# A change to a kernel

A Trainium2 kernel in Tile. Each change is traced through the code before it is run; then its result is given, and at the end why.

## The inputs

From the reference program:

~~~python
D_MODEL = 1024
BATCH = 1
SEQ = 1024
DEPTH = 2
DEC_BATCH = 8
DEC_SEQ = 4
PAST_LEN = 4096
PAGE_SIZE = 128
N_AB = (DEPTH + 1) // 2
N_C = DEPTH // 2
GLA_HEADS = 4
GLA_DK = 64
GLA_DV = 128
GLA_RANK = 16
GLA_TAU = 16.0
GLA_CHUNK = 64
MLA_HEADS = 8
MLA_Q_LORA = 256
MLA_KV_LORA = 256
MLA_NOPE = 64
MLA_ROPE = 32
MLA_V = 64
MLA_SCALE = (MLA_NOPE + MLA_ROPE) ** -0.5
ROPE_THETA = 10000.0
Q_BLOCK = 128
CONV_W = 31
D_FF = 4 * D_MODEL
EPS = 1e-6
GLA_QK_W = GLA_HEADS * GLA_DK
GLA_V_W = GLA_HEADS * GLA_DV
MLA_OUT_W = MLA_HEADS * MLA_V
D_MIX_OUT = GLA_V_W + MLA_OUT_W
SPLIT_POINTS = (GLA_QK_W,
                2 * GLA_QK_W,
                2 * GLA_QK_W + GLA_V_W,
                2 * GLA_QK_W + GLA_V_W + GLA_RANK,
                2 * GLA_QK_W + 2 * GLA_V_W + GLA_RANK,
                2 * GLA_QK_W + 2 * GLA_V_W + GLA_RANK + MLA_Q_LORA)
D_IN = SPLIT_POINTS[-1] + MLA_KV_LORA + MLA_ROPE
kernel_name = 'hybrid_gla_mla_conformer_decode_step'
~~~

The reference program's inputs, by name, type and shape:

~~~text
x_prompt: float32 [1, 1024, 1024]
x_sample: float32 [8, 4, 1024]
cache_kv: float32 [1, 320, 128, 256]
cache_kr: float32 [1, 320, 128, 32]
state_gla: float32 [1, 8, 4, 64, 128]
state_conv: float32 [1, 8, 30, 1024]
page_table: int32 [8, 32]
norm_mix: float32 [2, 1024]
norm_mlp: float32 [2, 1024]
norm_final: float32 [1024]
w_in: float32 [1, 1024, 2096]
w_gate_a2: float32 [1, 16, 256]
b_gate_a: float32 [1, 256]
gla_norm: float32 [1, 128]
mla_q_norm: float32 [1, 256]
mla_kv_norm: float32 [1, 256]
w_uq: float32 [1, 256, 768]
w_ukv: float32 [1, 256, 1024]
w_out_ab: float32 [1, 1024, 1024]
w_pw1: float32 [1, 1024, 2048]
b_pw1: float32 [1, 2048]
w_dw: float32 [1, 31, 1024]
b_dw: float32 [1, 1024]
conv_ln_g: float32 [1, 1024]
conv_ln_b: float32 [1, 1024]
w_pw2: float32 [1, 1024, 1024]
b_pw2: float32 [1, 1024]
w_up: float32 [2, 1024, 4096]
w_down: float32 [2, 4096, 1024]
~~~

## The kernel

This version passes the check below. Parts that the changes do not touch are left out, as marked.

~~~python
import numpy as np
from contextlib import ExitStack
import concourse.bass as bass
import concourse.tile as tile
from concourse import mybir
F32 = mybir.dt.float32
F32R = mybir.dt.float32r
BF = mybir.dt.bfloat16
I32 = mybir.dt.int32
AF = mybir.ActivationFunctionType
OP = mybir.AluOpType
AX = mybir.AxisListType
D = 1024
KD = D // 128
SEQ = 1024
NB = 8
TS = 4
NS = NB * TS
T = SEQ + NS
CH = 352
NCH = T // CH
# ... lines 22 to 31 left out
CW = 31
# ... lines 33 to 38 left out
def consts():
# ... lines 40 to 57 left out
    pos = np.concatenate([np.arange(SEQ), PAST + np.tile(np.arange(TS), NB)]).astype(np.float32)
    inv = np.power(np.float32(10000.0), -np.arange(0, ROPE, 2, dtype=np.float32) / np.float32(ROPE))
    ang = pos[:, None] * inv[None, :].astype(np.float32)
    ang = np.concatenate([ang, ang], axis=-1).T
    r = np.ones((128, T), np.float32)
# ... lines 63 to 65 left out
UNITS = ([("akr",)] + [("in", 128, c) for c in (0, 128, 256, 384)] + [("in", 256, c, i) for c in (512, 768) for i in range(2)] +
         [("in", 128, c) for c in range(1040, 2064, 128)] + [("out", 128, c) for c in range(0, D, 128)] +
         [("up%d" % l, 128, c) for l in range(2) for c in range(0, DFF, 128)] +
         [("down%d" % l, 256, c, b) for l in range(2) for b in range(8) for c in range(0, D, 256)] +
         [("p1", 128, c) for c in range(0, 2 * D, 128)] + [("p2", 128, c) for c in range(0, D, 128)])
UNIT = {u: i for i, u in enumerate(UNITS)}
def layout(inputs):
# ... lines 73 to 85 left out
    d["w_ukT"] = d["w_uk"].T
# ... lines 87 to 91 left out
    for l in range(2):
        src["up%d" % l], src["down%d" % l] = inputs["w_up"][l], inputs["w_down"][l]
# ... lines 94 to 102 left out
OUTS = {"y": (128, KD, T), "kv": (128, 2, T), "kr": (ROPE, T), "gla_prompt": (1, 1, 4, 64, 128),
        "gla_sample": (1, 8, 4, 64, 128), "conv_prompt": (128, KD, CW - 1), "conv_sample": (128, KD, NB, CW - 1)}
def result(o):
# ... lines 106 to 108 left out
    y, kv, kr = rows(o["y"]), rows(o["kv"]), np.ascontiguousarray(o["kr"].T)
    return (y[NS:].reshape(1, SEQ, D), y[:NS].reshape(NB, TS, D), kv[:SEQ].reshape(1, 1, SEQ, LAT),
            kr[:SEQ].reshape(1, 1, SEQ, ROPE), o["gla_prompt"], rows(o["conv_prompt"]).reshape(1, 1, CW - 1, D),
            kv[SEQ:].reshape(1, NB, TS, LAT), kr[SEQ:].reshape(1, NB, TS, ROPE), o["gla_sample"],
            rows(o["conv_sample"]).reshape(1, NB, CW - 1, D))
def program(tc, A):
    with ExitStack() as ctx:
        _program(ctx, tc, A)
def _program(ctx, tc, A):
# ... lines 118 to 137 left out
    sb = ctx.enter_context(tc.tile_pool(name="sb", bufs=1))
# ... lines 139 to 143 left out
    def TY(cols=1, n="y"):
        return sb.tile([128, cols], F32, name=nm(n), tag="y", bufs=24)
# ... lines 146 to 156 left out
                setattr(self, tag, tagged(p, tag, *size) if size else p)
            for tag, (bufs, banks) in psum.items():
                setattr(self, tag, tagged(q, tag, bufs, 512 * banks))
        def close(self):
            self.cm.close()
    def mm(o, l, r, start=True, stop=True):
        pe.matmul(o, lhsT=l, rhs=r, start=start, stop=stop)
    def f(ap):
        return ap.bitcast(F32)
    flip = [0]
    def evac(out, in_):
        flip[0] ^= 1
        if flip[0]:
            act.copy(out, in_)
        else:
            dve.tensor_copy(out, in_)
    ident = sb.tile([128, 128], F32, name="ident")
    ones = sb.tile([128, 128], F32, name="ones")
    dve.memset(ones, 1.0)
    act.copy(TY(), ones[:, 0:1])
    par = sb.tile([128, P_DW], F32, name="par")
    parh = sb.tile([128, P_DW], F32, name="parh")
    sp.dma_start(par, A["par"][:, :P_DW])
    def tr(out, in_, k=128, p0=0):
        pe.transpose(out, in_, ident[p0:p0 + k, p0:p0 + k])
    toks = [(i * 128, 128) for i in range(8)] + [(SEQ, NS)]
    chunks = [(c * CH, CH) for c in range(NCH)]
    ABC = (0, 1, 2)
    def cs_(c):
        return slice(c * CH, c * CH + CH)
    def rsqrt_ops(ss, div, np_, n, tmp, res=None):
        h, t = (tmp(n, n="rs")[:np_, :n] for _ in range(2))
        y = (res or tmp)(n, n="ry")[:np_, :n]
        yield y
        yield dve.tensor_scalar(h, ss, 1.0 / div, EPS, op0=OP.mult, op1=OP.add)
        yield dve.tensor_scalar(t.bitcast(I32), h.bitcast(I32), 1, None, op0=OP.logical_shift_right)
        yield dve.tensor_scalar(y.bitcast(I32), t.bitcast(I32), -1.0, float(0x5f3759df), op0=OP.mult, op1=OP.add)
        yield dve.tensor_scalar(h, h, -0.5, None, op0=OP.mult)
        for _ in range(3):
            yield dve.tensor_tensor(t, y, y, OP.mult)
            yield dve.tensor_tensor(t, t, h, OP.mult)
            yield dve.scalar_tensor_tensor(y, t, 1.5, y, op0=OP.add, op1=OP.mult)
    def rsqrt(*a):
        return list(rsqrt_ops(*a))[0]
    def pinned(o, l, r, start=True, stop=True):
        tc.keep_in_program_order(pe.matmul(o, lhsT=l, rhs=r, start=start, stop=stop))
    def spread(y, n, ps, prod=mm):
        w, hb = n // 4, 512 if prod is pinned else n // 2
        p = ps()
        for g in range(4):
            o = hb * (g // 2) + w * (g % 2)
            prod(p[:, o:o + w], ident[:, 32 * g:32 * g + 1].to_broadcast([128, 128]), y)
        return p
    def rstd(x, n, div, tmp, ps, prod=mm, res=None):
        w = n // 4
        p = ps()
        for g in range(4):
            prod(p[32 * g:32 * g + 32, :w], ones[:, :32], x[:, g * w:g * w + w])
        return spread(rsqrt(p[:, :w], div, 128, w, tmp, res), n, ps, prod)
    class Weights:
        def __init__(self):
# ... lines 218 to 223 stand in the diff
            return range(i, i + len(us))
        def load(self, upto):
            while self.ir < min(upto, len(self.units)):
                r = self.tile(1024, n="wr")
                sp.dma_start(r, A["w"][UNIT[self.units[self.ir]]])
                if self.units[self.ir] == ("akr",):
                    v = r.rearrange("p (k m) -> p k m", m=128)[:, :, 96:112]
                    dve.tensor_scalar(v, v, -1.0, None, op0=OP.mult)
                self.raw[self.ir] = r
                self.ir += 1
        def split(self, upto):
            self.load(upto)
# ... lines 236 to 254 stand in the diff
        for i, k in enumerate(ks):
            for j, (a, b) in enumerate(((0, 0), (1, 0), (0, 1))):
                mm(out, wsel(a, k), xs[b][k][:, c0:c0 + n],
                   start=i == 0 and j == 0, stop=i == len(ks) - 1 and j == 2)
    def wsel(hl, w=128, off=0):
        return lambda part, k: hl[part][:, k * w + off:k * w + off + 128]
    gmix = [par[:, P_MIX + 8 * l:P_MIX + 8 * l + 8] for l in range(2)]
    gmlp = [par[:, P_MLP + 8 * l:P_MLP + 8 * l + 8] for l in range(2)]
    BGQ, credit = [], [0.0]
    def pump(us):
        credit[0] += us
        while BGQ and BGQ[0][0] <= credit[0]:
            cost, fn = BGQ.pop(0)
            credit[0] -= cost
            if callable(fn):
                pinned_(fn)()
        if not BGQ:
            credit[0] = 0.0
    def flush(c):
        if c in [x[1] for x in BGQ]:
            while BGQ[0][1] is not c:
                fn = BGQ.pop(0)[1]
                if callable(fn):
                    pinned_(fn)()
            BGQ.pop(0)
    chains, done, busy = {}, {}, dict(pe=0.0, dve=0.0, act=0.0, pool=0.0)
    def stage(chain, name, fn, subs, deps=()):
        chains.setdefault(chain, []).append((name, fn, subs, deps))
    def emit_next(wait):
        best = None
        for c, q in chains.items():
            if q and all(d in done for d in q[0][3]):
                ready = max([0.0] + [done[d] for d in q[0][3]])
                if wait or ready <= busy["pe"] + (PE_SLACK if q[0][2][0][0] == "pe" else OTHER_SLACK):
                    if best is None or ready < best[0]:
                        best = ready, c
        if best is None:
            return False
        t, c = best
        name, fn, subs, _ = chains[c].pop(0)
        for e, cost in subs:
            if e in busy:
                busy[e] = t = max(t, busy[e]) + cost
                t += 0.15
            else:
                t += cost
        done[name] = t
        pinned_(fn)()
        return True
    def beat(pe_us, **other):
        busy["pe"] += pe_us
        for e, us in other.items():
            busy[e] = max(busy[e], busy["pe"]) + us
        while emit_next(False):
            pass
    def finish(names):
        while any(n not in done for n in names):
            if not emit_next(True):
                raise ValueError
            busy["pe"] = max(busy["pe"], min(busy["pe"] + 1.0, max(done.values())))
    keep_cm = ExitStack()
    keep = keep_cm.enter_context(tc.tile_pool(name="keep", bufs=1, reuse_waits="tile"))
    TK = tagged(keep, "k", 7, T)
# ... lines 318 to 321 left out
    idx = keep.tile([128, NB, NU], I32, name="idx")
    identb, maskb = keep.tile([128, 128], BF, name="identb"), keep.tile([128, 128], BF, name="maskb")
    kr = keep.tile([128, T], F32, name="kr")
    cnew = keep.tile([128, LAT], F32, name="cnew")
    ph = Phase("A", dict(T=(30, T), vs=(2, 256), s=(5, CH), rs=(2, 3 * CH // 4), ry=(3, CH // 4), yl=(1, 3 * CH // 4), E=(2, 832), rq=(2, 1152), ek=(2, 256),
                         ak=(2, 384), jk=(2, 128), S=(2, 128), ss=(2, 16), acc=(3, CH), sb=()), dict(b=(2, 1), g=(6, 1)))
    TT, SM, PS, PG = ph.T, ph.s, ph.b, ph.g
    W.tile = TT
    R = ph.sb.tile([128, T], F32, name="R")
    lvf = ph.sb.tile([128, O_NM - O_LV], F32, name="lvf")
    lvm = lvf.bitcast(I32)
    vbm = bcst[:, O_VB - O_NM:O_VB - O_NM + NB]
    rtok = ph.sb.tile([128, 9], F32, name="rtok")
    def tables():
        mkf, pt = SM(128, n="mkf"), SM(NB * NPG, I32, n="pt")
        nc.scalar.dma_start(mkf, A["const"][:, O_MM:O_MM + 128])
        nc.scalar.dma_start(pt, A["page_table"].rearrange("b u -> (b u)")[None, :].to_broadcast([128, NB * NPG]))
        pool.tensor_copy(identb, ident)
        pool.tensor_copy(maskb, mkf)
        for s in range(4):
            r = slice(32 * s, 32 * s + 32)
            dve.tensor_scalar(idx[r], pt[r].rearrange("p (b u s) -> p b u s", b=NB, s=4)[:, :, :, s], 32.0,
                              iota[r], op0=OP.mult, op1=OP.add)
    st = {}
    IT = 1.0 / 16.0
    X = [[TT(T, F32R, n="xh") for k in range(KD)], [TT(T, F32R, n="xl") for k in range(KD)]]
    raw = {}
    def load_x(c):
        raw[c] = []
        for k0, n in ((0, 3), (3, 3), (6, 2)):
            r = TT(n="xr")
            sp.dma_start(r[:, :n * CH].rearrange("p (k t) -> p k t", k=n), A["x"][:, k0:k0 + n, cs_(c)])
            raw[c] += [r[:, i * CH:i * CH + CH] for i in range(n)]
    def prep(c, *beside):
# ... lines 356 to 358 left out
        for k in range(KD):
            hi, lo, g = X[0][k][:, cs_(c)], X[1][k][:, cs_(c)], gmix[0][:, k:k + 1]
            x = raw[c][k]
            act.activation(hi, x, AF.Copy, scale=g)
            dve.scalar_tensor_tensor(lo, x, g, f(hi), op0=OP.mult, op1=OP.subtract)
# ... lines 364 to 372 left out
        raw.pop(c)
    def factor(c):
        p, w = st.pop(("ss", c)), CH // 4
        ops = rsqrt_ops(p[:, :w], float(D), 128, w, ph.rs, ph.ry)
        y = next(ops)
        yield from ops
        yield act.copy(R[:, cs_(c)], spread(y, CH, PG)[:, :CH])
# ... lines 380 to 385 left out
    def unit(us, ev, **other):
        hl = []
        def chunk(c):
            c0, n = chunks[c]
            p = PS()
            prod(p[:, :n], wsel(hl[0]), X, c0, n)
            ev(p[:, :n], c0, n, c)
            beat(24 * 0.15, **(other or dict(dve=0.45)))
        return [(us if c == 0 else [], lambda *h, c=c: (hl.extend(h), chunk(c))) for c in ABC]
# ... lines 395 to 406 left out
    def gate_setup():
        w2 = st["w2"] = ph.E(256, n="w2")
        pool.memset(w2, 0.0)
        nc.gpsimd.dma_start(w2[:16], A["w_gate_a2"][0])
# ... lines 411 to 413 left out
        pool.memset(rst[:, SEQ:].rearrange("p (c w) -> p c w", w=TS)[:, :, 0:1], 0.0)
    def gate_log():
# ... lines 416 to 418 left out
        for j in range(2):
            bias = par[:, P_BG + j:P_BG + j + 1]
            for c0, n in chunks:
                p = PS()
                mm(p[:, :n], w2[:, 128 * j:128 * j + 128], akr[:, c0:c0 + n])
                dve.tensor_scalar(xa[j][:, c0:c0 + n], p[:, :n], bias, 0.0, op0=OP.add, op1=OP.min)
                act.activation(la[j][:, c0:c0 + n], p[:, :n], AF.Abs, bias=bias)
        for j in range(2):
            act.activation(la[j], la[j], AF.Exp, scale=-1.0)
        for j in range(2):
            act.activation(la[j], la[j], AF.Ln, bias=ones[:, 0:1])
            dve.tensor_tensor(la[j], xa[j], la[j], OP.subtract)
            dve.tensor_tensor_scan(st["B"][j], rst, la[j], 0.0, op0=OP.mult, op1=OP.add)
    def do_kr():
        akr = st.pop("akr")
        rp = TT(n="rope")
        sp.dma_start(rp[64:128], A["rope"][64:128])
        pool.tensor_tensor(akr[64:128], akr[64:128], rp[64:128], OP.mult)
        for c0, n in chunks:
            p = PS()
            mm(p[:, :n], sel, akr[:, c0:c0 + n])
            act.copy(kr[:, c0:c0 + n], p[:, :n])
# ... lines 441 to 449 left out
    def do_v(j):
        hls = []
        def row(i):
# ... lines 453 to 457 left out
            for k in range(KD):
                w = hls[k // 4]
                for x, (a, b) in enumerate(((0, 0), (1, 0), (0, 1))):
                    mm(p[:n, :256], X[a][k][:, t0:t0 + n], w[b][:, (k % 4) * 256:(k % 4) * 256 + 256],
                       start=k == 0 and x == 0, stop=k == KD - 1 and x == 2)
            act.activation(v[i // 4][:n, (i % 4) * 256:(i % 4) * 256 + 256], p[:n, :256], AF.Copy, scale=rtok[:n, i:i + 1])
            beat(24 * 0.11, act=0.3)
        us = [("in", 256, 512 + 256 * j, i) for i in range(2)]
        return [(us if i == 0 else [], lambda *h, i=i: (hls.extend(h), row(i))) for i in range(9)]
    def vrow(i, j, h, n=128):
        return st["v", j][i // 4][:n, (i % 4) * 256 + h * 128:(i % 4) * 256 + h * 128 + 128]
    def do_lat(name, j):
        if j == 0:
            st[name, "acc"], st["cz" if name == "c" else "Q"] = {}, [] if name == "c" else [[], []]
        def ev(p, c0, n, c):
            if c == 0:
                if name == "c":
                    st["cz"].append(TK(n="cz"))
                else:
                    for part in range(2):
                        st["Q"][part].append(TK(T, F32R, n="q"))
            z = st["cz"][j][:, c0:c0 + n] if name == "c" else SM(n="z")
            dve.tensor_tensor(z, p, R[:, c0:c0 + n], OP.mult)
            if name == "q":
                hi, lo = (st["Q"][part][j][:, c0:c0 + n] for part in range(2))
                act.copy(hi, z)
                dve.tensor_tensor(lo, z, f(hi), OP.subtract)
# ... lines 485 to 487 left out
            else:
                a, s = st[name, "acc"][c], SM(n="sq")
                act.activation(s, z, AF.Square)
                pool.tensor_tensor(a, a, s, OP.add)
        return unit(w1((1808 if name == "c" else 1552) + 128 * j), ev, **(dict(dve=0.45, act=0.4) if name == "c" else dict(dve=0.9, act=0.8)))
    def do_g(h):
        def ev(p, c0, n, c):
# ... lines 495 to 497 left out
            act.activation(th, s, AF.Tanh, scale=0.5)
            dve.scalar_tensor_tensor(g[:, c0:c0 + n], th, 1.0, s, op0=OP.add, op1=OP.mult)
# ... lines 500 to 504 left out
    def level_exp(B, n, nl, e):
        o, offs = 0, []
        for ls in GRP:
# ... lines 508 to 511 left out
            for l in ls:
# ... lines 513 to 516 left out
                if l == 0:
                    pool.tensor_tensor(e[:, o:o + n // 2].rearrange("p (b w) -> p b w", w=1), br, ref, OP.subtract)
                    o += n // 2
                else:
                    el, er = halves(e[:, o:o + n], hb)
                    pool.tensor_tensor(el, ref, bl, OP.subtract)
                    pool.tensor_tensor(er, br, ref, OP.subtract)
                    o += n
            act.activation(e[:, o0:o], e[:, o0:o], AF.Exp, scale=IT)
# ... lines 526 to 543 left out
    def gla_item(j, i):
        cs = slice(128 * i, 128 * i + 128)
        z = {}
        def exps():
# ... lines 548 to 553 left out
            pool.tensor_tensor(kd, B[:, 127:128].to_broadcast([128, 128]), B, OP.subtract)
            act.activation(eb, B, AF.Exp, scale=IT)
            act.activation(kd, kd, AF.Exp, scale=IT)
            z["e"] = level_exp(B, 128, 7, ph.E(n="e"))
            pool.tensor_tensor(kd, kd, kk, OP.mult)
        def scale():
# ... lines 560 to 563 left out
            for h, r in enumerate(HR):
                pool.memset(dq[HR[1 - h], h, :], 0.0)
                act.copy(dq[r, h, :], qq[r])
# ... lines 567 to 577 left out
        def masks():
# ... lines 579 to 581 left out
            act.copy(ak[:, 256:384], b3[:, 128:256])
# ... lines 583 to 600 left out
        def state():
# ... lines 602 to 605 left out
            if i:
                dve.scalar_tensor_tensor(sn, st["S", j], ek[:, 127:128], su, op0=OP.mult, op1=OP.add)
# ... lines 608 to 611 left out
            act.copy(o, z.pop("o")[:, :256])
# ... lines 613 to 615 left out
            if i == 7:
                sp.dma_start(A["gla_prompt"][0, 0, 2 * j:2 * j + 2].rearrange("h d v -> (h d) v"), sn)
        return dict(exps=exps, scale=scale, scores=scores, masks=masks, outs=outs, state=state)
    def gla_norm(j, half):
# ... lines 620 to 622 left out
        def scale(i):
            def go():
                for h in range(2):
                    o = st["ot", j][half][:, 256 * i + 128 * h:256 * i + 128 * h + 128]
                    act.activation(o, o, AF.Copy, scale=z["r"][:, 2 * i + h:2 * i + h + 1])
# ... lines 628 to 636 left out
        return root, [scale(i) for i in range(4)], back(0), back(1)
    def gla_sample(j):
        b4 = lambda y: y.rearrange("p (b t) -> p b t", t=TS)
        v2 = lambda y: y.rearrange("p (b v) -> p b v", b=2)
        sin, sout = A["state_gla"][0], A["gla_sample"][0]
        z = {}
        def exps():
            B, kk, qq = (y[:, SEQ:T] for y in (st["B"][j], st["k", j], st["q", j]))
# ... lines 645 to 647 left out
            qe = sx[:, 128:192].rearrange("p (b h t) -> p b h t", b=NB, h=2)
            dq = two(sx[:, 64:128])
            pool.memset(sx[:, 64:192], 0.0)
            act.activation(e, B, AF.Exp, scale=IT)
            pool.tensor_tensor(b4(kd), b4(B)[:, :, 3:4].to_broadcast([128, NB, TS]), b4(B), OP.subtract)
            act.activation(kd, kd, AF.Exp, scale=IT)
            z["e"] = level_exp(B, 32, 2, sx[:, 192:256])
            for h, r in enumerate(HR):
                act.copy(dq[r, h, :], qq[r])
# ... lines 657 to 659 left out
            for h, r in enumerate(HR):
                sp.dma_start(z["s0"][r].rearrange("p (b v) -> p b v", b=NB), sin[:, 2 * j + h].rearrange("b d v -> d b v"))
            z["ebl"] = TY(NB, n="ebl")
            dve.tensor_copy(z["ebl"][:, :, None], b4(e)[:, :, 3:4])
        def scores():
            kk = st["k", j][:, SEQ:T]
# ... lines 666 to 672 left out
        def masks():
# ... lines 674 to 676 left out
            act.copy(ak[:32, 64:192], b1[:32, 256:384])
# ... lines 678 to 684 left out
        def states(b0):
            def go():
                s0 = z["s0"][:, 128 * b0:128 * b0 + 256]
                qe = z["sx"][:, 128:192].rearrange("p (b h t) -> p b h t", b=NB, h=2)
# ... lines 689 to 691 left out
                for b in (b0, b0 + 1):
                    mm(oo[:, :, TS * b:TS * b + TS], v2(s0)[:, b - b0], qe[:, b])
# ... lines 694 to 699 left out
                dve.tensor_tensor(s0, s0, p[:, :256], OP.add)
                if b0 == NB - 2:
                    for h, r in enumerate(HR):
                        nc.gpsimd.dma_start(sout[:, 2 * j + h].rearrange("b d v -> d b v"),
                                            z["s0"][r].rearrange("p (b v) -> p b v", b=NB))
            return go
        def outs():
# ... lines 707 to 711 left out
            act.copy(o, oo)
            dve.tensor_tensor(o, o, oi, OP.add)
            sq = z.pop("sx")[:, 192:256]
            act.activation(sq, o, AF.Square)
            r = rstd(sq, 64, 128.0, ph.rs, PG, res=ph.ry)
            dve.scalar_tensor_tensor(o, o, parh[:, P_GN:P_GN + 1], r[:, :64], op0=OP.mult, op1=OP.mult)
        def gate():
            o = two(z.pop("o"))
            for h in range(2):
                g = st["g", 2 * j + h][:, SEQ:T]
                dve.tensor_tensor(g, g, o[:, h, :], OP.mult)
        return exps, scores, masks, [states(b0) for b0 in range(0, NB, 2)], outs, gate
    def lat_norm(name):
        z, w = {}, CH // 4
        def root():
            acc = st.pop((name, "acc"))
            p = PG()
            if name == "q":
                st["tabq"] = TK(n="tabq")
                sp.dma_start(st["tabq"], A["rope"])
# ... lines 732 to 734 left out
            z["y"] = rsqrt(p[:, :3 * w], float(LAT), 128, 3 * w, ph.rs, ph.yl)
# ... lines 736 to 747 left out
    def lat_out():
        for j in range(2):
            sp.dma_start(A["kv"][:, j, :], st["cz"][j])
        sp.dma_start(A["kr"], kr[64:96])
        p = PS()
        for j in range(2):
            tr(p[:NS, j * 128:j * 128 + 128], st["cz"][j][:, SEQ:T])
        act.copy(cnew[:NS], p[:NS, :LAT])
    mix_dram = dram.tile([128, KD, T], F32, name="mix_dram")
# ... lines 757 to 760 left out
    def gla(j):
        for i in range(8):
# ... lines 763 to 765 left out
            stage("scale", ("scale", n), it["scale"], [("act", 0.4), ("dve", 2.8), ("lag", 0.3)], [("exps", n)] + at("outs", 2))
            stage("scores", ("scores", n), it["scores"], [("pe", 2.3)], [("scale", n)] + at("masks", 1) + at("state", 2))
# ... lines 768 to 779 left out
        for half in range(2):
            root, scale, *back = gla_norm(j, half)
            stage("n", ("nroot", j, half), root, [("dve", 1.5), ("lag", 4.0)], [("state", 8 * j + 3 + 4 * half)])
            for i in range(4):
                stage("n", ("nscale", j, half, i), scale[i], [("act", 0.6)], [("nroot", j, half)])
# ... lines 785 to 797 left out
    for t, o, n in ((ident, O_ID, 128), (sel, O_SEL, 128), (lvf, O_LV, O_NM - O_LV)):
        nc.scalar.dma_start(t, A["const"][:, o:o + n])
    nc.scalar.dma_start(bcst, A["const"][:, O_NM:])
# ... lines 801 to 805 left out
    steps = [([("akr",)], hold.append, 0), side(lambda: load_x(0)), side(lambda: W.load(3)), side(lambda: load_x(1)),
             side(lambda: load_x(2)), side(gate_setup), prep_(0), side(lambda: W.split(2)),
# ... lines 808 to 816 left out
    steps += do_v(0) + [side(do_kr), mark("go", 0)] + do_k(1) + do_q(1) + do_v(1) + [mark("go", 1)]
    for h in range(2):
        steps += do_g(h) + [mark("g", h)]
    steps += [side(lambda: finish([("out", 0, h) for h in range(2)] + [("exps", 7)]))] + do_g(2) + [mark("g", 2)]
    for x in "cq":
        steps += do_lat(x, 0) + do_lat(x, 1) + [mark("lat", x)]
    steps += do_g(3) + [mark("g", 3)]
    steps += [side(lambda: finish([x[0] for q in chains.values() for x in q]))]
    W.after = lambda: busy.update(act=max(busy["act"], busy["pe"]) + 0.95, dve=max(busy["dve"], busy["pe"]) + 1.13)
    run(steps, 1, 1)
    W.after = lambda: None
    cz, Q, tabq = st["cz"], st["Q"], st["tabq"]
    ph.close()
    w_uq = A["w_uq"][0]
    ph = Phase("B", dict(c=(4, T), k0=(4, SEQ), w=(1, 1152), wr=(1, 1536), s=(2, CH), q=(4, T), k1=(4, SEQ), om=(2, 256),
                         P=(1, SEQ), p=(1, 512), PT=(2, SEQ), pT=(2, 512), kr=(2, 512), V=(4, SEQ), sb=(), kv=(8, 1024),
                         sP=(2, 512), O=(3, LAT), cT=(6, 512)), dict(sc=(2, 2), b=(4, 1)))
    SM, PS = ph.s, ph.b
    NU = 8
    kv_src = A["cache_kv"][0].rearrange("n (r j) c -> (n r) (j c)", j=4)
    kr_src = A["cache_kr"].rearrange("n d j r -> (n d) (j r)")
# ... lines 838 to 853 left out
    def prep_wq(hp, wq_=wq_, wp=wp, wqs=wqs):
# ... lines 855 to 863 left out
        act.copy(wqs[0], wp)
        dve.tensor_tensor(wqs[1], wp, f(wqs[0]), OP.subtract)
    def prep_uk(hp):
        sp.dma_start(ukr.rearrange("p (k m) -> p k m", k=2),
                          A["w_uk"].rearrange("(k p) m -> p k m", p=128)[:, :, 128 * hp:128 * hp + 128])
        act.copy(uk[0], ukr)
        dve.tensor_tensor(uk[1], ukr, f(uk[0]), OP.subtract)
# ... lines 871 to 874 left out
    def proj_q(h, c):
        def go():
# ... lines 877 to 879 left out
            hi, lo = (z[:, c0:c0 + n] for z in QT[h])
            dve.tensor_tensor(s, p[:, :n], tabq[:, c0:c0 + n], OP.mult)
            act.copy(hi, s)
            dve.tensor_tensor(lo, s, f(hi), OP.subtract)
        return go
    QT = [[ph.q(T, F32R, n="q") for _ in range(2)] for h in range(2)]
    VM = [ph.V(n="vm") for _ in range(4)]
    C = [[ph.c(T, F32R, n="c") for _ in range(2)] for part in range(2)]
    cs = [ph.sb.tile([128, NS], F32, name=f"cs{j}") for j in range(2)]
    ks = ph.sb.tile([128, NS], F32, name="ks")
    KK = {0: [[ph.k0(SEQ, F32R, n="kk") for _ in range(2)] for h in range(2)]}
    uv = [], []
    def head():
        prep_wq(0)
        prep_uk(0)
        pool.tensor_copy(ks, kr[:, SEQ:T])
        for j in range(2):
            pool.tensor_copy(cs[j], cz[j][:, SEQ:T])
        for x in range(8):
            gather(x)
        for j in range(2):
            act.copy(C[0][j], cz[j])
            dve.tensor_tensor(C[1][j], cz[j], f(C[0][j]), OP.subtract)
        for k in range(2):
            r = ph.cT(n="uvr")
            sp.dma_start(r, A["w_uv"][128 * k:128 * k + 128])
            for part in range(2):
                uv[part].append(ph.cT(512, F32R, n="uv"))
            act.copy(uv[0][k], r)
            dve.tensor_tensor(uv[1][k], r, f(uv[0][k]), OP.subtract)
        kh, kl = KK[0][0]
        act.copy(kh[64:128], kr[64:128, :SEQ])
        dve.tensor_tensor(kl[64:128], kr[64:128, :SEQ], f(kh[64:128]), OP.subtract)
# ... lines 913 to 920 left out
    def proj_k(hp, c0):
        def go():
            p = PS()
            prod(p, lambda part, k: uk[part][:, 128 * k:128 * k + 128], C, c0, 512, range(2))
            for h in range(2):
                hi, lo = (z[0:64, c0:c0 + 512] for z in KK[hp % 2][h])
                act.copy(hi, p[64 * h:64 * h + 64])
                dve.tensor_tensor(lo, p[64 * h:64 * h + 64], f(hi), OP.subtract)
# ... lines 929 to 939 left out
    def score(hp, i, h):
        def go():
# ... lines 942 to 954 left out
            dve.tensor_reduce(nmx, sv, AX.XY if len(wid) > 1 else AX.X, OP.max, negate=True)
# ... lines 956 to 972 left out
    def values(hp, i):
        def go():
# ... lines 975 to 984 left out
            (dve.tensor_copy if (hp, i) == (3, 7) else act.copy)(OM[x][:, (i % 2) * 128:(i % 2) * 128 + 128], p[:, :128])
# ... lines 986 to 989 left out
    qpe = cz[0][:, :SEQ].rearrange("p (j b m) -> p j b m", j=4, b=NB)
    qpn = cz[1][:, 512:768].rearrange("p (b m) -> p b m", b=NB)
    qlat = cz[1][:, :512].rearrange("p (k b m) -> p k b m", k=2, b=NB)
# ... lines 993 to 999 left out
    def samp_q(hp):
        def go():
            for h in range(2):
                p = qproj(h, SEQ, NS, WS.pop(hp) if h else WS[hp])
                dve.tensor_tensor(qs[:, 2 * hp + h, :], p[:, :NS], tabq[:, SEQ:T], OP.mult)
        return go
    def samp_lat():
# ... lines 1007 to 1010 left out
        pv = p[:, :HM * NS].rearrange("p (h b t) -> p b h t", h=HM, b=NB)
# ... lines 1012 to 1014 left out
        act.copy(qpn[64:96].rearrange("p b (h t) -> p b h t", h=HM), pv[64:96])
# ... lines 1016 to 1018 left out
        for h in range(2):
            act.copy(qn[64 * h:64 * h + 64, :, h, :], qs4[0:64, :, h, :])
        wkT = ph.P(n="wkT").rearrange("p (x c) -> p x c", x=4)
        sp.dma_start(wkT, A["w_ukT"].rearrange("(x p) c -> p x c", p=128))
        for k in range(2):
# ... lines 1024 to 1026 left out
            evac(qlat[:, k].rearrange("p b (h t) -> p b h t", h=HM),
                 p[:, :256].rearrange("p (h b t) -> p b h t", h=HM, b=NB))
    def soft(g, sc, n):
        mx, l = TY(n="mx"), TY(n="l")
        dve.tensor_reduce(mx, sc, AX.X, OP.max, negate=True)
        al = None
        if M[g] is not None:
            al, old = TY(n="al"), M[g]
            dve.tensor_tensor(mx, mx, old, OP.min)
            dve.tensor_tensor(al, mx, old, OP.subtract)
# ... lines 1037 to 1040 left out
        if L[g] is not None:
            dve.scalar_tensor_tensor(l, L[g], al, l, op0=OP.mult, op1=OP.add)
        L[g] = l
        return pt, al
    def accum(g, p, al):
# ... lines 1046 to 1048 left out
        else:
            dve.scalar_tensor_tensor(o, O[g], al, p[:, :LAT], op0=OP.mult, op1=OP.add)
        O[g] = o
    def samp_new(g):
        z = {}
        def scores():
# ... lines 1055 to 1062 left out
            dve.tensor_tensor(s, p[:, :NS], newmask[:, 32 * g:32 * g + 32], OP.add)
            z["pt"], z["al"] = soft(g, s, NS)
        def turn():
# ... lines 1066 to 1068 left out
            act.copy(z["tt"][:NS], p[:NS, :128])
# ... lines 1070 to 1076 left out
    def samp_tr(n, k, bi):
        def go():
            kvt = KVT[4 * n + bi]
            CT[n, k, bi] = ct = ph.cT(n="cT")
# ... lines 1081 to 1083 left out
            evac(ct, p)
# ... lines 1085 to 1125 left out
    def samp_end(g):
# ... lines 1127 to 1131 left out
        if g == 0:
            OL.append(ph.sP(n="ol").rearrange("p (k b m) -> p k b m", k=2, b=NB))
        evac(OL[0][:, :, 4 * g:4 * g + 4, :], p[:, :256].rearrange("p (k b m) -> p k b m", k=2, b=4))
    OL = []
    def samp_out():
        uvs = []
        for k in range(2):
            uvs.append(ph.cT(n="uvs"))
            sp.dma_start(uvs[k], A["w_uv"][128 * k:128 * k + 128])
        om = ph.O(128, n="oms")
        for hp in range(4):
            p = PS()
            for k in range(2):
                for h in range(2):
                    hh = 2 * hp + h
                    mm(p[64 * h:64 * h + 64, :NS].rearrange("p (b t) -> p b t", b=NB), uvs[k][:, 64 * hh:64 * hh + 64],
                       OL[0][:, k].rearrange("p b (h t) -> p h b t", h=HM)[:, hh], start=k == 0, stop=k == 1)
            act.copy(om[:, NS * hp:NS * hp + NS], p[:, :NS])
# ... lines 1150 to 1159 left out
    at = {x: n for n, x in enumerate(main)}
    for n, (hp, i, h) in enumerate(main):
        like = [m for m in range(n) if (main[m][1] > 3) == (i > 3)]
        deps = [(("S", n - 2), 0.6 + 0.2 * (main[n - 2][1] + 1))] if n > 1 else [("lat", 1.0)]
        deps += [(("T", m), 0.0) for m in like[-1:]]
# ... lines 1165 to 1168 left out
        deps += [(("T", m), lat(i) - 0.8) for m in like[-1:]] + [(("V", *main[m][:2]), 0.0) for m in like[-2:-1]]
        piece("T", ("T", n), 0.11 * (i + 1), trans(hp, i, h), deps, (i + 4) // 4)
        if h:
            piece("V", ("V", hp, i), 0.27 * (i + 1), values(hp, i), [(("T", n), 1.0)], 1, 0.6)
# ... lines 1173 to 1183 left out
    piece("s0", "lat", 1.0, samp_lat, [(("sq", 3), 0.7)], 3)
    z = [samp_new(0), samp_new(1)]
    for x, l in enumerate((3.0, 2.0, 1.0)):
        for g in range(2):
            piece("s0", ("new", x, g), 0.3, z[g][x], [(("new", x - 1, g) if x else "lat", l)], 1)
    NS_ = len(order)
    for n in range(NS_):
        for k in range(2):
            for b in (0, 2):
                deps = []
                if n:
                    deps.append((("sc", n - 1, k), 0.0) if b == 0 else (("sc", n - 1 + k, 1 - k), 0.0))
                if n > 1:
                    deps.append((("val", n - 2), GLAT))
                else:
                    deps = [(("sc", 0, 0), 0.0)] if k and b else []
                def go(n=n, k=k, b=b):
                    samp_tr(n, k, b)()
                    samp_tr(n, k, b + 1)()
                piece("c", ("tr", n, k, b), 0.88, go, deps, 2)
            piece("c", ("sc", n, k), 0.9 + 1.0 * k, samp_score(n, k),
                  [(("tr", n, k, 2), 1.1), (("new", 0, n % 2), 0.0) if k else ("lat", 1.5)], 0 if k else 1, 6.0)
        piece("v", ("turn", n), 0.44, samp_turn(n), [(("sc", n, 1), 2.6), (("new", 2, n % 2), 0.0)], 1)
        piece("v", ("val", n), 0.9, samp_val(n), [(("turn", n), 1.1)], 1, 0.6)
    for g in range(2):
        piece("v", ("end", g), 0.22, lambda g=g: samp_end(g), [(("val", NS_ - 2 + g), 1.2)], 1)
    piece("v", "out", 1.0, samp_out, [(("end", 1), 1.0)], 4, 0.5)
    after = {"lat": second_keys, ("sq", 1): lambda: samp_prep(3)}
    for hp in range(3):
        after["q", hp, 1, 1] = lambda hp=hp: (prep_wq(hp + 1), prep_uk(hp + 1))
    samp_prep(1)
    samp_prep(2)
    total = {c: sum(x[1] for x in q) for c, q in chains.items()}
    left = dict(total)
    rank = {"q": 0, "s0": 0, "v": 1, "V": 1, "T": 2, "S": 3, "c": 3, "vm": 2}
    t, banks = 0.0, [0.0] * 4
    while any(chains.values()):
        best = None
        for c, q in chains.items():
            if not q:
                continue
            name, cost, fn, deps, nb, hold = q[0]
            if any(d not in end for d, _ in deps):
                continue
            ready = max([t] + [end[d] + l for d, l in deps] + (sorted(banks)[nb - 1:nb] if nb else []))
            key = (max(ready - t, 0.0) > SLACK and ready, rank[c], -(left[c] / total[c] * (1.0 - EARLY) + EARLY) if c == 'c' else -left[c] / total[c])
            if best is None or key < best[0]:
                best = key, c, ready
        _, c, ready = best
        name, cost, fn, deps, nb, hold = chains[c].pop(0)
        left[c] -= cost
        t = ready + cost
        end[name] = t
        banks = sorted(banks)
        banks[:nb] = [t + hold] * nb
        pinned_(fn, (nc.tensor,))()
        if name in after:
            after[name]()
    ph.close()
    keep_cm.close()
    W0 = 528
# ... lines 1245 to 1252 stand in the diff
        return slice(OFF[c], OFF[c] + WID[c])
    def SMC(c, **kw):
        return SM(**kw)[:, :WID[c]]
    def h2(ap):
        return ap.rearrange("p (h n) -> p h n", h=2)
    def pv(p, c):
        return h2(p)[:, :, :WID[c] // 2]
    W.tile = ph.W
    wdw = ph.sb.tile([128, KD, CW], F32, name="wdw")
    xT = [ph.x(n="x") for k in range(KD)]
    XN, RT = {}, {}
    def split_x(src, m, c):
        if m == 0:
            XN[c] = [[], []]
        hi, lo = (ph.X(GW, F32R, n="x" + n)[:, :WID[c]] for n in "hl")
        act.copy(hi, src)
        dve.tensor_tensor(lo, src, f(hi), OP.subtract)
        XN[c][0].append(hi)
        XN[c][1].append(lo)
    NC_ = CW - 1
    u_dram = dram.tile([128, KD, NC_ + T], F32, name="u_dram")
    class Norm:
        def __init__(self, gain):
            self.gain, self.acc = gain, {}
        def square(self, m, c):
            if m == 0:
                self.acc[c] = ph.lS(n="acc")[:, :WID[c]]
                act.activation(self.acc[c], xT[m][:, gs(c)], AF.Square)
            else:
                s = SMC(c, n="sq")
                act.activation(s, xT[m][:, gs(c)], AF.Square)
                pool.tensor_tensor(self.acc[c], self.acc[c], s, OP.add)
        def split(self, m, c):
            if m == 0:
                XN[c] = [[], []]
            hi, lo = (ph.X(GW, F32R, n="x" + n)[:, :WID[c]] for n in "hl")
            x, g = xT[m][:, gs(c)], self.gain[:, m:m + 1]
            act.activation(hi, x, AF.Copy, scale=g)
            dve.scalar_tensor_tensor(lo, x, g, f(hi), op0=OP.mult, op1=OP.subtract)
            XN[c][0].append(hi)
            XN[c][1].append(lo)
        def put(self, m, c):
            self.square(m, c)
            self.split(m, c)
        def root(self, c):
            RT[c] = ph.r(n="r")[:, :WID[c]]
            act.copy(h2(RT[c]), pv(rstd(self.acc.pop(c), WID[c], float(D), ph.rs, PQ, pinned), c))
        def done(self, c):
            self.root(c)
            for m in range(KD):
                self.split(m, c)
    steps = []
    def step(fn, *us):
        steps.append((list(us), fn))
    def load_mix(c, k, queue):
        def go():
            t = SMC(c, n="mx")
            queue.dma_start(t, mix_dram[:, k, gs(c)])
            split_x(t, k, c)
        return go
# ... lines 1313 to 1323 left out
    def out_proj(m, c):
        def go(hl):
            if c == 0:
                sp.dma_start(xT[m][:, NS:], A["x"][:, m, :SEQ])
                sp.dma_start(xT[m][:, :NS], A["x"][:, m, SEQ:])
            p = dense(hl, XN[c], c)
            x = h2(xT[m][:, gs(c)])
            dve.tensor_tensor(x, x, p, OP.add)
# ... lines 1332 to 1334 left out
    def up(l, b, j, cs):
        def go(hl):
            for c in cs:
                p = dense(hl, XN[c], c)
                ah, al = (ph.a(GW, F32R, n="a" + n)[:, :WID[c]] for n in "hl")
# ... lines 1340 to 1342 left out
                act.copy(ah, s2)
                dve.tensor_tensor(al, s2, f(ah), OP.subtract)
                pump(PE_T * WID[c] * 24)
                AH[l, b, j, c] = (ah, al)
        step(go, ("up%d" % l, 128, b * 512 + j * 128))
    def down(l, b, cs, put=None, done=None):
        def unit(u):
            def go(hl):
                for mi in range(2):
                    m = 2 * u + mi
                    for c in cs:
# ... lines 1354 to 1356 left out
                        dve.tensor_tensor(x, x, p, OP.add)
# ... lines 1358 to 1372 left out
    def conv_item(m, c):
# ... lines 1374 to 1378 left out
        def load():
            st["u"], st["y"] = ph.cu(n="u"), ph.X(n="y")[:, :WID[c]]
            Y[m, c] = st["y"]
            sp.dma_start(st["u"][:, :np_ + NC_], u_dram[:, m, p0:p0 + np_ + NC_])
        def tap(j):
            w, i = wdw[:, m, j:j + 1], st["u"][:, j:j + np_]
            y = st["y"][:, s0:]
            if j == 0:
                act.activation(y, i, AF.Identity, bias=bd, scale=w)
            else:
                dve.scalar_tensor_tensor(y, i, w, y, op0=OP.mult, op1=OP.add)
        def taps(j0):
            for j in range(j0, min(j0 + 2, CW)):
                tap(j)
        def old():
            us = ph.cs(n="us").rearrange("p (b s) -> p b s", b=NB)
            nc.sync.dma_start(us[:, :, :NC_], A["state_conv"][:, m])
            sp.dma_start(us[:, :, NC_:], u_dram[:, m, NC_ + SEQ:].rearrange("p (b t) -> p b t", b=NB))
            for h in range(2):
                b0 = NB // 2 * h
                win = ph.cw(n="win").rearrange("p (b t j) -> p b t j", b=NB // 2, t=TS)
                uw = bass.AP(tensor=us.tensor, offset=us.offset + b0 * (NC_ + TS),
                             ap=[list(us.ap[0]), [NC_ + TS, NB // 2], [1, TS], [1, CW]])
                dve.tensor_tensor(win, uw, wdw[:, m, None, None, :].to_broadcast([128, NB // 2, TS, CW]), OP.mult)
                yv = st["y"][:, b0 * TS:b0 * TS + NS // 2]
                dve.tensor_reduce(yv.rearrange("p (b t) -> p b t", t=TS), win, AX.X, OP.add)
            dve.tensor_scalar(st["y"][:, :NS], st["y"][:, :NS], bd, None, op0=OP.add)
        def total():
            y = st["y"]
            if m == 0:
                LNS[c] = ph.lS(n="lsum")[:, :WID[c]]
                act.copy(LNS[c], y)
            else:
                dve.tensor_tensor(LNS[c], LNS[c], y, OP.add)
        q = [(CONV_T[c], lambda j=j: taps(j)) for j in range(0, CW, 2)]
# ... lines 1414 to 1416 left out
        return load, q
    def conv_norm(c):
        st = {}
        def mean():
# ... lines 1421 to 1424 left out
            st["mean"] = ph.ct(n="mean")[:, :WID[c]]
            act.activation(h2(st["mean"]), pv(p, c), AF.Copy, scale=1.0 / D)
        def centre(m):
            y = Y[m, c]
            dve.tensor_tensor(y, y, st["mean"], OP.subtract)
            if m == 0:
                act.activation(LNS[c], y, AF.Square)
            else:
                s = ph.ct(n="sq")[:, :WID[c]]
                act.activation(s, y, AF.Square)
                dve.tensor_tensor(LNS[c], LNS[c], s, OP.add)
        def root():
            st["q"] = ph.ct(n="q")[:, :WID[c]]
            act.copy(h2(st["q"]), pv(rstd(LNS[c], WID[c], float(D), ph.rs, PQ, pinned), c))
        def swish(m):
            y, o, th = Y.pop((m, c)), ph.ct(n="o")[:, :WID[c]], ph.ct(n="th")[:, :WID[c]]
            dve.scalar_tensor_tensor(o, y, par[:, P_LG + m:P_LG + m + 1], st["q"], op0=OP.mult, op1=OP.mult)
            act.activation(th, o, AF.Tanh, bias=parh[:, P_LB + m:P_LB + m + 1], scale=0.5)
            act.activation(o, o, AF.Identity, bias=parh[:, P_LB + m:P_LB + m + 1], scale=0.5)
            dve.scalar_tensor_tensor(o, th, 1.0, o, op0=OP.add, op1=OP.mult)
# ... lines 1445 to 1447 left out
    def conv_queue(c):
        items = [conv_item(m, c) for m in range(KD)]
        q = []
        for m, (load, body) in enumerate(items):
            if m == 0:
                q.append((0.0, load))
# ... lines 1454 to 1459 left out
    def pw1(m, cs):
        def go(hv, hg):
            for c in cs:
# ... lines 1463 to 1466 left out
                act.activation(sv, sv, AF.Identity, bias=parh[:, P_B1 + m:P_B1 + m + 1], scale=0.5)
                act.activation(sg, sg, AF.Tanh, bias=parh[:, P_B1 + 8 + m:P_B1 + 9 + m], scale=0.5)
                dve.scalar_tensor_tensor(u, sg, 1.0, sv, op0=OP.add, op1=OP.mult)
                if c == 0:
                    sp.dma_start(u_dram[:, m, NC_:NC_ + W0 - NS], u[:, NS:])
                    sp.dma_start(u_dram[:, m, NC_ + SEQ:], u[:, :NS])
                    sp.dma_start(A["conv_sample"][:, m, :, NC_ - TS:], u[:, :NS].rearrange("p (b t) -> p b t", b=NB))
                else:
                    sp.dma_start(u_dram[:, m, NC_ + W0 - NS:NC_ + SEQ], u)
                    sp.dma_start(A["conv_prompt"][:, m], u[:, WID[1] - NC_:])
                pump(PE_T * WID[c] * 48)
        step(go, *[("p1", 128, D * h + 128 * m) for h in range(2)])
    def pw2(m, cs):
        def go(hl):
            for c in cs:
                p = dense(hl, XN[c], c)
                x = h2(xT[m][:, gs(c)])
                dve.scalar_tensor_tensor(x, p, par[:, P_B2 + m:P_B2 + m + 1], x, op0=OP.add, op1=OP.add)
# ... lines 1485 to 1489 left out
    def final(c):
        r = pv(rstd(fin.acc.pop(c), WID[c], float(D), ph.rs, PQ, pinned), c)
        for m in range(KD):
            t = SMC(c, n="yo")
            dve.scalar_tensor_tensor(h2(t), h2(xT[m][:, gs(c)]), fin.gain[:, m:m + 1], r, op0=OP.mult, op1=OP.mult)
            sp.dma_start(A["y"][:, m, gs(c)], t)
    LAST = []
    def last_down(h):
# ... lines 1498 to 1501 left out
        def unit(u):
            def go(hl):
                for m in (2 * u, 2 * u + 1):
# ... lines 1505 to 1510 left out
                    dve.tensor_tensor(x, x, p, OP.add)
# ... lines 1512 to 1518 left out
                    if 0 < m < 6:
                        pool.tensor_tensor(z["s"][0], z["s"][0], s, OP.add)
# ... lines 1521 to 1527 left out
        def norm():
# ... lines 1529 to 1532 left out
            r = spread(rsqrt(q[:, :w], float(D), 128, w, ph.rs), n, PQ)[:, :n]
            def scale(m):
# ... lines 1535 to 1538 left out
                if m % 2:
                    sp.dma_start(A["y"][:, m - 1:m + 1, cs], h2(z["t"]))
            for m in range(KD):
                if h:
                    scale(m)
                else:
                    LAST.append(lambda m=m: scale(m))
        for u in range(4):
            step(unit(u), ("down1", 256, 256 * u, 7))
    for k in range(KD):
        step(load_mix(0, k, nc.gpsimd))
    for c in GS_:
        for m in range(KD):
            step(out_proj(m, c), ("out", 128, 128 * m))
            if c == 0:
                step(load_mix(1, m, sp))
        step(lambda c=c: n_mlp0.done(c))
    def ups(l, b, cs, js=range(4)):
        for j in js:
            up(l, b, j, cs)
    def old_rows():
        zz = ph.ct(n="zz")[:, :KD * NC_]
        pool.memset(zz, 0.0)
        sp.dma_start(u_dram[:, :, :NC_], zz.rearrange("p (k s) -> p k s", k=KD))
        sp.dma_start(wdw, A["par"][:, P_DW:].rearrange("p (k j) -> p k j", k=KD))
        for m in range(KD):
            sp.dma_start(A["conv_sample"][:, m, :, 0:NC_ - TS], A["state_conv"][:, m, :, TS:])
    mixed = dict(put=n_mix.put, done=n_mix.root)
    for b in range(8):
        ups(0, b, G0, range(1 if b else 0, 4))
        if b < 7:
            up(0, b + 1, 0, G0)
            down(0, b, G0)
        if b == 4:
            step(pinned_(old_rows, (nc.sync, nc.gpsimd)))
    up(0, 0, 0, G1)
    down(0, 7, G0, **mixed)
    ups(0, 0, G1, range(1, 4))
    for m in range(KD):
        pw1(m, G0)
    step(lambda: conv_queue(0))
    for b in range(8):
        if b:
            ups(0, b, G1, range(1, 4))
        if b < 7:
            up(0, b + 1, 0, G1)
        down(0, b, G1, **(mixed if b == 7 else {}))
    for m in range(7):
        pw1(m, G1)
    step(lambda: flush(0))
    for m in range(KD):
        pw2(m, G0)
    step(lambda: n_mlp1.done(0))
    pw1(7, G1)
    step(lambda: conv_queue(1))
    last = dict(put=fin.square, done=final)
    def mlp1(b0, b1, c):
        for b in range(b0, b1):
            ups(1, b, c, range(0 if b == b0 else 1, 4))
            if b < b1 - 1:
                up(1, b + 1, 0, c)
            if b < 7 or c == G0:
                down(1, b, c, **(last if b == 7 else {}))
    mlp1(0, 7, G0)
    step(lambda: flush(1))
    for m in range(KD):
        pw2(m, G1)
    step(lambda: n_mlp1.done(1))
    mlp1(7, 8, G0)
# ... lines 1608 to 1614 stand in the diff
    from concourse.bass_utils import run_bass_kernel_spmd
    nc = bacc.Bacc("TRN2", target_bir_lowering=False, num_devices=1)
    arrays, A = {}, {}
    for name, a in layout(inputs).items():
        arrays["in_" + name] = a
        A[name] = nc.dram_tensor("in_" + name, a.shape, mybir.dt.from_np(a.dtype), kind="ExternalInput").ap()
    for name, shape in OUTS.items():
        A[name] = nc.dram_tensor("out_" + name, shape, F32, kind="ExternalOutput").ap()
    with tile.TileContext(nc) as tc:
        program(tc, A)
    r = run_bass_kernel_spmd(nc, [arrays], core_ids=[0])
    return result({name: r.results[0]["out_" + name] for name in OUTS})
~~~

## The check

Each version is built for the chip and then run in the instruction-level simulator with its race detector on. The run must end, and the outputs must be finite and agree with the reference within bounds. A version can fail by a data race, a semaphore race, a deadlock, NaN or inf, wrong values, a read of memory that it has not written, or a refusal by the build. The simulator fills memory that was never written with NaN and refuses most reads of bytes that still belong to an earlier tile. Tile gives a tile its slot at its first write; tiles of one tag take their slots in the order in which the code first writes them, while other ready work may be reordered; a deadlock over slots is found when the kernel is built.

## Change 1, to the kernel above

~~~diff
--- before.py
+++ after.py
@@ -218,6 +218,7 @@
             self.units, self.raw, self.hl = [], {}, {}
             self.ir = self.ih = 0
             self.after = lambda: None
+            self.by_dma = lambda i: False
         def add(self, us):
             i = len(self.units)
             self.units += us
@@ -236,19 +237,30 @@
             while self.ih < min(upto, len(self.units)):
                 r = self.raw.pop(self.ih)
                 hi, lo = self.tile(1024, F32R, n="wh"), self.tile(1024, F32R, n="wl")
-                act.copy(hi, r)
-                dve.tensor_tensor(lo, r, f(hi), OP.subtract)
+                if self.by_dma(self.ih):
+                    act.activation(lo, r, AF.Copy, scale=-1.0)
+                    act.copy(hi, r)
+                    nc.gpsimd.dma_start(lo, A["w"][UNIT[self.units[self.ih]]], accum_op=OP.add)
+                else:
+                    act.copy(hi, r)
+                    dve.tensor_tensor(lo, r, f(hi), OP.subtract)
                 self.hl[self.ih] = (hi, lo)
                 self.after()
                 self.ih += 1
     W = Weights()
-    def run(steps, raw=2, ahead=1):
+    def run(steps, raw=2, ahead=1, cap=0):
         ids = [W.add(s[0]) for s in steps]
         for rg, (us, fn, *r) in zip(ids, steps):
             if us:
                 W.split(rg.stop)
-                W.load(rg.stop + (r[0] if r else raw))
-                W.split(rg.stop + (0 if r else ahead))
+                if r or not cap:
+                    W.load(rg.stop + (r[0] if r else raw))
+                    W.split(rg.stop + (0 if r else ahead))
+                else:
+                    n = max(1, min(ahead, (cap - 2 * len(us) - 1) // 2))
+                    W.load(rg.stop + n)
+                    W.split(rg.stop + n)
+                    W.load(rg.stop + n + max(1, cap - 2 * len(us) - 2 * n))
             fn(*[W.hl.pop(i) for i in rg])
     def prod(out, wsel, xs, c0, n, ks=range(KD)):
         ks = list(ks)
@@ -1245,8 +1257,8 @@
     WID, OFF = (W0, T - W0), (0, W0)
     GW = max(WID)
     ph = Phase("C", dict(a=(11, GW), r=(2, GW), lS=(2, GW), cu=(2, GW + CW - 1), cs=(1, NB * (CW - 1 + TS)),
-                         W=(8, 1024), s=(6, GW), x=(8, T), sb=(), cw=(1, NB // 2 * TS * CW),
-                         rs=(4, GW // 4), ct=(6, GW), X=(32, GW)), dict(b=(3, 2), q=(1, 2)))
+                         W=(9, 1024), s=(6, GW), x=(8, T), sb=(), cw=(1, NB // 2 * TS * CW),
+                         rs=(4, GW // 4), ct=(5, GW), X=(32, GW)), dict(b=(3, 2), q=(1, 2)))
     SM, PS, PQ = ph.s, ph.b, ph.q
     G0, G1, GS_ = (0,), (1,), (0, 1)
     def gs(c):
@@ -1608,7 +1620,11 @@
     mlp1(0, 8, G1)
     last_down(0)
     last_down(1)
-    run(steps, 2, 1)
+    first = len(W.units)
+    def in_mlp(i):
+        return i >= first and W.units[i][0][:2] in ("up", "do")
+    W.by_dma = in_mlp
+    run(steps, 2, 2, 9)
     ph.close()
 def kernel(**inputs):
     import concourse.bacc as bacc
~~~

### Trace

1. The diff, hunk by hunk.
- Hunk 1 adds `self.by_dma = lambda i: False` to `Weights`; no instruction.
- Hunk 2, in `split`: when `by_dma` is true, ScalarE writes `lo` (tag `W`, `[128, 1024]` `F32R`) from `r` with scale -1, ScalarE writes `hi`, and a GpSimd DMA with `accum_op=OP.add` adds the DRAM unit `A["w"][...]` into `lo`. The VectorE subtract goes for those units.
- Hunk 2, in `run`: new argument `cap` and a new load/split look-ahead when `cap` is set.
- Hunk 3, phase C pools: `W` from 8 to 9 slots of 1024 columns, `ct` from 6 to 5 slots of `GW` = 528 columns.
- Hunk 4: `by_dma` becomes true for phase C units named `up..` or `do..`; the call becomes `run(steps, 2, 2, 9)`.

2. Phase A. `run(steps, 1, 1)` leaves `cap=0`, so `if r or not cap` takes the two old lines, and `by_dma` is still False. The `akr` unit, whose `r` is negated in part after its load, therefore never meets the DMA path, where the DRAM copy would differ from `r`.

3. Which units use the DMA path. `W.units[i][0][:2]` gives "ou", "up", "do", "p1", "p2"; only "up" and "do" match. `W.by_dma = in_mlp` is set before `run`, and `W.add` fills `units` before the first `split`. The indices are valid.

4. Legality of the new operands. `act.activation(lo, r, AF.Copy, scale=-1.0)` has the form of `act.activation(hi, x, AF.Copy, scale=g)` in `prep`, with SBUF in, `F32R` SBUF out and an immediate scale as in `mean()`. For the DMA, the Trainium skill, DMA: Bandwidth & Descriptors, states that accumulation and casting are available only on the GpSimd queue, and that a float32r destination always counts as a cast. This DMA is both, and it is issued from `nc.gpsimd`. Shapes match the load `sp.dma_start(r, A["w"][UNIT[...]])`: 128 x 1024, each element named once. Whether cast and accumulate may be combined, or whether a DMA-written `F32R` tile may feed a matmul, the Trainium skill does not say; that stays open as a possible refusal.

5. Values in `lo`. Old path: `lo = r - f(hi)`, the part of `r` lost when ScalarE writes `F32R`. New path: `lo` first holds the `F32R` write of `-r`, then the DMA adds the DRAM word, equal to `r`. With a sign-symmetric rounding, `-round(r) + r` is the same residual. Were the write not rounding at all, both paths give 0 with `hi = r`. Likely the `lo` part enters the products of the `up` and `down` units only as the pair `(1, 0)`, as it does in `prod`, so a last-bit difference in the residual is far below the size of `hi`. Every byte of `lo` is written by the activation before the accumulate reads it, so no NaN fill is added.

6. Order on `lo`. Three accesses: ScalarE write, DMA read-modify-write, matmul read. The same skill page warns that an accumulating DMA holds nothing between its read and its write, so a write landing in between is lost. The DMA names `lo` as its destination, which Tile tracks as a write after the activation's write and guards with a semaphore; the matmuls wait on the DMA as the last writer. `act.copy(hi, r)`, the next ScalarE instruction, touches `hi` and `r` only. `A["w"]` is only read. Each split makes a fresh `lo` tile, so no second accumulate targets those bytes while the tile lives.

7. Waits lost with the subtract. It carried hi-before-lo and a read of `r`. The matmuls read `hi` directly and wait on `act.copy` themselves; `r` is now released after two ScalarE reads.

8. Slots of tag `W`, one-unit steps. `len(us)=1`: `n = max(1, min(2, (9-2-1)//2)) = 2`; last load reaches `stop + 2 + max(1, 9-2-4) = stop + 5`. First trip, `stop = first+1`: `split(stop)` holds raw0, lo0, hi0 (3), then frees raw0. `load(stop+2)` adds raw1, raw2 (4). Splitting unit 1 peaks at 6, unit 2 at 7, ending at 6. `load(stop+5)` adds raw3, raw4, raw5: 9. Middle trip i: unit i-1 is released after its matmuls, leaving pairs i, i+1 and raw i+2..i+4 = 7. The split of i+2 needs 2 more while raw i+2 lives: 9, then 8. One load: 9. The count equals the 9 slots and never exceeds them. At the end `min(upto, len(self.units))` stops the loads and the count falls.

9. Two-unit steps (`pw1`). `n = max(1, min(2, (9-4-1)//2)) = 2`; last load reaches `stop + 2 + max(1, 9-4-4) = stop + 3`. Entering from a one-unit step at unit i: pairs i, i+1, raw i+2..i+4 = 7, `stop = i+2`. Split i+2 peaks at 9, ends at 8 (three pairs, two raw). Split i+3 needs 8 + 2 = 10. Does that deadlock?

10. Testing the tenth tile. For a `p1` unit the order is `hi` then `lo`; the ninth slot goes to `hi` of i+3, and `lo` of i+3 waits for a release. Candidates: the pairs i and i+1, released by the matmuls of `go(hv, hg)`. Those matmuls read pairs i, i+1 and `XN`, not `lo` of i+3. They come later in program text, but a slot is given at the first write and other ready work may be reordered. The evacuation in `pw1` writes other tags. So the matmuls run, four slots free, and the subtract proceeds. In steady `pw1` trips the entry is pairs j, j+1 and raw j+2 (5); load j+3 (6); split j+2 (8, then 7); split j+3 (9, then 8); load j+4 (9). Only the entry trips, twice or three times with `pw1(7, G1)`, exceed 9. The weak spot is an instruction pinned in program order behind the waiting subtract on VectorE; `pump` runs after the evacuation of each chunk, and `pinned_` is among the lines left out.

11. Tag `ct`, 5 slots. `conv_norm` holds `mean`, one `sq` at a time, then `q`, then `o` and `th` per `swish`. Even with `mean` alive the peak is mean, q, o, th = 4; `zz` in `old_rows` is released by its DMA much earlier. Uses in `pw1` or lines 1445 to 1447 are left out. The printed count stays under 5.

12. Space. `W` grows 4096 bytes per partition; `ct` shrinks 528 x 4 = 2112; net +1984 bytes. The printed SBUF tags of phase C, before each slot is padded to 32 bytes: a 23232, r 4224, lS 4224, cu 4464, cs 1088, W 36864, s 12672, x 33792, cw 1984, rs 2112, ct 10560, X 67584 = 202800 bytes, plus `wdw` 992 = 203792. The Trainium skill, SBUF — State Buffer, gives about 208 KiB usable, leaving about 9000 for the outer `sb` pool: `ident` and `ones` 1024, 24 `y` slots, `par`, `parh` and tiles left out. `P_DW` is not printed, so the total cannot be closed; the `ct` cut suggests it is tight.

13. Weighing. No printed line gives a certain fault. Possible ones, in order of meeting: a build refusal of the casting accumulate into `F32R` or of space, then a slot deadlock at the entry to `pw1`, which step 10 resolves through matmuls that do not need the waiting tile. The riskiest new access is the accumulate into `lo`, closed by `act.activation(lo, r, AF.Copy, scale=-1.0)` writing the whole tile first and Tile's write-after-write wait. The forecast is that the version passes.

Verdict before the run: it passes the check (chance of passing: 57 in 100).

### Result

The version passed the check. It also gave the right result on a Trainium2 chip.

## Why change 1 passed

A near version deadlocked:

~~~text
DeadlockException: Deadlock detected!
Tile wr65_380 (needed by I-381, InstDMACopy from kernel.py::127) is waiting for a slot of tag 'T' of pool 'sAT' (bufs=30); all of that tag's slots are held by a59_368, rst33_183, wh19_154, wh43_252, wh60_370, wl20_155, wl44_253, wl61_371, wr62_374, wr63_376, wr64_378, xh2_129, xh3_130, xh4_131, xh5_132, xh6_133, xh7_134, xh8_135, xh9_136, xl10_137, xl11_138, xl12_139, xl13_140, xl14_141, xl15_142, xl16_143, xl17_144, xr29_174, xr30_176, xr31_178.
Tile b88_581 (needed by I-582, InstMatmult from kernel.py::127) is waiting for a slot of tag 'b' of pool 'pA' (bufs=2); all of that tag's slots are held by b86_529, b87_555.
[cut]
~~~

From that version to this one:

~~~diff
--- before.py
+++ after.py
@@ -249,11 +249,12 @@
                 self.ih += 1
     W = Weights()
-    def run(steps, raw=2, ahead=1, cap=8):
+    def run(steps, raw=2, ahead=1, cap=0):
         ids = [W.add(s[0]) for s in steps]
         for rg, (us, fn, *r) in zip(ids, steps):
             if us:
                 W.split(rg.stop)
-                if r:
-                    W.load(rg.stop + r[0])
+                if r or not cap:
+                    W.load(rg.stop + (r[0] if r else raw))
+                    W.split(rg.stop + (0 if r else ahead))
                 else:
                     n = max(1, min(ahead, (cap - 2 * len(us) - 1) // 2))
~~~

The easiest break was a slot deadlock from the deeper look-ahead. The default `cap=0` with `if r or not cap:` keeps phase A's `run(steps, 1, 1)` on the old look-ahead, which loads and splits to `rg.stop + 1`.

With `cap=8` a one-unit step gets `n` = 1 and loads to `rg.stop + 1 + 4`, four more raw tiles in tag `T`, since `W.tile = TT`. The message shows it: 16 `xh`/`xl`, 3 `xr`, 6 `wh`/`wl`, `wr62` to `wr64`, `a59` and `rst33` fill all 30 slots, and the fourth raw tile `wr65_380` waits.

The rule is the check's statement on Tile, not a skill page: tiles of one tag are first written in code order. Likely a later `T` tile that a split writes queues behind `wr65_380`, both `b` slots stay held, I-582 cannot run and no weights are released; the message is cut before naming that pair.

In phase C the count reaches 10 against 9 slots on entering `pw1`, but `W.tile = ph.W` serves weights alone in the printed lines, so the step's matmuls free four slots.

The accumulate into `lo` is issued from `nc.gpsimd`, as the Trainium skill, DMA: Bandwidth & Descriptors, requires, after the activation writes the whole tile. The chip run gave right values.

The trace in hindsight. Steps 2 and 10 decided it; step 2 named the `cap=0` guard without seeing the deadlock it prevents. The slot counts and the 203792 bytes recount correctly.

Step 10's "twice or three times" is three. Its waiting subtract covers two entries: at `pw1(7, G1)` unit i+3 is an `up1` unit, so `lo` takes the ninth slot and `act.copy(hi, r)` waits.

Resting on left-out lines: step 10's "writes other tags" and `pinned_`, step 11's `ct` peak, step 12's total, step 5 for `up` (whose `dense` is not printed) and `down`.

The result settles the casting accumulate into `F32R`, the space and the `pw1` entry. Over-asking with `W` at 8 slots: not run.

To carry over. When a look-ahead argument is added to a helper called from several phases, count live tiles at every call, defaults included, against that phase's `bufs`. Where the count exceeds the slots, check whether the work that frees a slot must first write a later tile of the same tag.
